# A change to a kernel

A Trainium2 kernel in Tile for eight cores. Each change is traced through the code before it is run; then its result is given, and at the end why.

## The inputs

From the reference program:

~~~python
D_MODEL = 2048
BATCH = 1
SEQ = 512
DEPTH = 1
CHUNK = 64
GDN_HEAD_DIM = 128
GDN_WIDTH = D_MODEL // 2
GDN_HEADS = GDN_WIDTH // GDN_HEAD_DIM
SC_WIDTH = D_MODEL - GDN_WIDTH
GDN_CONV = 4
SC_CONV = 3
FFN_CONV = 3
N_MEM = 256
XATTN_HEADS = 4
XATTN_HEAD_DIM = D_MODEL // XATTN_HEADS
D_FF = ((8 * D_MODEL // 3 + 255) // 256) * 256
N_MIX_IN = 4 * GDN_WIDTH + 2 * GDN_HEADS + 3 * SC_WIDTH
EPS = 1e-6
kernel_name = 'hybrid_gdn_shortconv_memxattn_convffn'
_drawn_inputs = setup_float32
def setup_float32(seed: int = 0) -> dict:
    key = jax.random.key(0)
    ks = jax.random.split(key, 24)
    L, D = DEPTH, D_MODEL
    out_scale = (3 * DEPTH) ** -0.5
    def normal(k, shape, std):
        return jax.random.normal(k, shape, jnp.float32) * std
    def gain(k, shape):
        return 1.0 + normal(k, shape, 0.02)
    dt = jnp.exp(jax.random.uniform(ks[6], (L, GDN_HEADS), jnp.float32,
                                    math.log(1e-3), math.log(1e-1)))
    return {
        'x': normal(ks[0], (BATCH, SEQ, D), 1.0),
        'mem': normal(ks[1], (BATCH, N_MEM, D), 1.0),
        'mix_norm': gain(ks[2], (L, D)),
        'w_mix_in': normal(ks[3], (L, D, N_MIX_IN), D ** -0.5),
        'gdn_conv': normal(ks[4], (L, GDN_CONV, 3 * GDN_WIDTH), GDN_CONV ** -0.5),
        'gdn_a_log': jnp.log(jax.random.uniform(ks[5], (L, GDN_HEADS), jnp.float32, 1.0, 16.0)),
        'gdn_dt_bias': dt + jnp.log(-jnp.expm1(-dt)),
        'gdn_out_norm': gain(ks[7], (L, GDN_HEAD_DIM)),
        'sc_conv': normal(ks[8], (L, SC_CONV, SC_WIDTH), SC_CONV ** -0.5),
        'w_mix_out': normal(ks[9], (L, D, D), D ** -0.5 * out_scale),
        'xattn_norm': gain(ks[10], (L, D)),
        'mem_norm': gain(ks[11], (L, D)),
        'w_xq': normal(ks[12], (L, D, D), D ** -0.5),
        'w_xk': normal(ks[13], (L, D, D), D ** -0.5),
        'w_xv': normal(ks[14], (L, D, D), D ** -0.5),
        'w_xo': normal(ks[15], (L, D, D), D ** -0.5 * out_scale),
        'ffn_norm': gain(ks[16], (L, D)),
        'w_ffn_up': normal(ks[17], (L, D, 2 * D_FF), D ** -0.5),
        'ffn_conv': normal(ks[18], (L, FFN_CONV, 2 * D_FF), FFN_CONV ** -0.5),
        'w_ffn_down': normal(ks[19], (L, D_FF, D), D_FF ** -0.5 * out_scale),
        'final_norm': gain(ks[20], (D,)),
    }
def setup_float32(seed=0):
    import zlib
    import numpy as np
    out = dict(_drawn_inputs(seed))
    spreads = {}
    factors = {'mix_norm': 3.627,
     'gdn_out_norm': 24.706,
     'xattn_norm': 8.0,
     'mem_norm': 8.0,
     'ffn_norm': 21.286,
     'final_norm': 8.252}
    for name, (base, spread) in spreads.items():
        noise = np.random.default_rng([zlib.crc32(name.encode()), seed]).standard_normal(out[name].shape)
        drawn = base * np.exp(spread * noise) if base else spread * noise
        out[name] = __import__('jax').numpy.asarray(drawn.astype(out[name].dtype))
    for name, factor in factors.items():
        out[name] = (out[name] * factor).astype(out[name].dtype)
    return out
def setup_inputs():
    return {k: jnp.asarray(v).astype(jnp.bfloat16) for k, v in setup_float32(0).items()}
~~~

## The kernel

This version passes the check below. Parts that the changes do not touch are left out, as marked.

~~~python
import numpy as np
import ml_dtypes
import concourse.tile as tile
import concourse.bass as bass
from concourse import mybir
AX = ("core_a", "core_b", "hbm")
ALU = mybir.AluOpType
AF = mybir.ActivationFunctionType
BF = mybir.dt.bfloat16
F32 = mybir.dt.float32
I32 = mybir.dt.int32
XYZ = mybir.AxisListType
G8 = [list(range(8))]
NW = 7
NX = 5
EPS = 1e-6
DFF = 5632
def input_shard_spec():
    return {
        "sc_conv": (None, None, AX),
        "w_mix_out": (None, None, AX),
        "xattn_norm": (None, AX),
        "ffn_norm": (None, AX),
        "final_norm": (AX,),
        "w_xk": (None, None, AX),
        "w_xv": (None, None, AX),
        "w_xo": (None, None, AX),
        "w_xq": (None, None, ("core_a", "core_b")),
        "w_ffn_down": (None, None, AX),
        "gdn_a_log": (None, AX),
        "gdn_dt_bias": (None, AX),
    }
def _tables():
    j = np.arange(128)[:, None]
    i = np.arange(128)[None, :]
    mats = [(i == j), (i >= j)]
    for m in range(7):
        b = 1 << m
        mats.append((j // (2 * b) == i // (2 * b)) & (j % (2 * b) < b) & (i % (2 * b) >= b))
    return np.stack([m.astype(np.float32) for m in mats], axis=1)
def kernel(tc, ins, outs):
    with tc.block(schedule_with_timeline_sim=True):
        _body(tc, ins, outs)
def _body(tc, ins, outs):
    nc = tc.nc
    V, S, T, D = nc.vector, nc.scalar, nc.tensor, nc.sync
# ... lines 47 to 51 left out
    pid = D.partition_id()
    vpid = V.partition_id()
    from contextlib import ExitStack, nullcontext
    es = ExitStack()
    sb = es.enter_context(tc.sbuf_pool(name="sb", bufs=1))
    pp = es.enter_context(tc.psum_pool(name="pp", bufs=1))
    def ps_mm(shape=(128, 512), dt=F32, nm="mm"):
        return pp.tile(list(shape), dt, tag="mm", bufs=3, name=nm)
    def ps_g(shape=(128, 512), dt=F32, nm="g"):
        return pp.tile(list(shape), dt, tag="g", bufs=3, name=nm)
    def ps_h(half, shape=(128, 512), dt=F32, nm="h"):
        return pp.tile(list(shape), dt, tag="h%d" % half, bufs=1, name=nm)
    def wt(shape, nm):
        return sb.tile(shape, BF, tag="W", bufs=NW, name=nm)
    nx = [0]
    def exchange(dst, src, rearrange=False):
        nx[0] += 1
        with tc.collective(replica_groups=G8, shared_outs=[dst], sems=1, stream="x%d" % (nx[0] % 4)) as cc:
            if rearrange:
                inc = cc.remote_dma_broadcast_einops(dst, src, remote_sem=cc.sems[0], rearrange="R p S f -> S p R f")
            else:
                inc = cc.remote_dma_broadcast_einops(dst, src, remote_sem=cc.sems[0], repeat="R p f -> S p R f")
            cc.wait_inc(cc.sems[0], inc, acquire=[dst])
    x = ins["x"][0]
    wm = ins["w_mix_in"][0].rearrange("(k p) n -> p k n", p=128)
    xv = x.rearrange("(a p) d -> p a d", p=128)
    xr = []
    wqkv = [wt([128, 8, 3, 128], "wqkv0"), wt([128, 8, 3, 128], "wqkv1")]
    wqs = wm[:, :, 0:3072].rearrange("p k (g c) -> p k g c", g=3)
    tbb = sb.tile([128, 9, 128], BF, name="tbb")
    tbf = sb.tile([128, 2, 128], F32, name="tbf")
    rows = sb.tile([128, 128], BF, name="rows")
    rowc = sb.tile([32, 128], BF, name="rowc")
    V.memset(rows[:], 0.0)
    V.memset(rowc[:], 0.0)
    rowm = sb.tile([32, 128], BF, name="rowm")
    P = nc.gpsimd
    ppid = P.partition_id()
    S.dma_start(out=tbb[:, 0:2, :], in_=tab_bf[:, 0:2, :])
    S.dma_start(out=rowm[0:16, :], in_=ins["mix_norm"][0].rearrange("(r c) -> r c", c=128))
    S.dma_start(out=rowm[16:32, :], in_=ins["mem_norm"][0].rearrange("(r c) -> r c", c=128))
    gcv = ins["gdn_conv"][0].rearrange("t (g c) -> t g c", g=3)
    fcv = ins["ffn_conv"][0]
    P.dma_start(out=tbf[:], in_=tab_f[:, :, :])
    for t4 in range(4):
        P.dma_start(out=rowc[3 * t4:3 * t4 + 3, :], in_=gcv[t4, :, bass.ds(ppid * 128, 128)])
    alog = sb.tile([128, 2], BF, name="alog")
    P.dma_start(out=alog[:, 0:1], in_=ins["gdn_a_log"][:, :].broadcast_to([128, 1]))
    P.dma_start(out=alog[:, 1:2], in_=ins["gdn_dt_bias"][:, :].broadcast_to([128, 1]))
    P.dma_start(out=rowc[12:15, :], in_=ins["sc_conv"][0])
    P.dma_start(out=rowc[15:16, :], in_=ins["gdn_out_norm"][:, :])
    P.dma_start(out=rows[47:49, :], in_=ins["xattn_norm"][0].rearrange("(r c) -> r c", c=128))
    P.dma_start(out=rows[49:51, :], in_=ins["ffn_norm"][0].rearrange("(r c) -> r c", c=128))
    for t3 in range(3):
        for gu in range(2):
            P.dma_start(out=rows[52 + 15 * gu + 5 * t3:57 + 15 * gu + 5 * t3, :],
                        in_=fcv[t3, bass.ds(ppid * 704 + gu * DFF, 640)].rearrange("(i c) -> i c", c=128))
    for gu in range(2):
        P.dma_start(out=rows[82:85, 64 * gu:64 * gu + 64], in_=fcv[:, bass.ds(ppid * 704 + gu * DFF + 640, 64)])
    P.dma_start(out=tbb[:, 2:9, :], in_=tab_bf[:, 2:9, :])
    wab = sb.tile([128, 16, 2, 8], BF, name="wab")
    def ldx(c):
        t = sb.tile([128, 4, 512], BF, tag="X", bufs=NX, name="xr")
        D.dma_start(out=t[:], in_=xv[:, :, c * 512:(c + 1) * 512])
        xr.append(t)
    def ldw(c):
        for k in range(4 * c, 4 * c + 4):
            D.dma_start(out=wqkv[k // 8][:, k % 8], in_=wqs[:, k, :, bass.ds(pid * 128, 128)])
    ldx(0)
    ldw(0)
    ldx(1)
    ldw(1)
    ldx(2)
    ldx(3)
    D.dma_start(out=wab[:].rearrange("p k g h -> p k (g h)"), in_=wm[:, :, 4096:4112])
    ldw(2)
    ldw(3)
    wzs = [wt([128, 8, 4, 128], "wzs0"), wt([128, 8, 4, 128], "wzs1")]
    for k in range(16):
        D.dma_start(out=wzs[k // 8][:, k % 8, 0, :], in_=wm[:, k, bass.ds(3072 + pid * 128, 128)])
    mraw = []
    for a in range(2):
        t = sb.tile([128, 2048], BF, tag="X", bufs=NX, name="mraw")
        D.dma_start(out=t[:], in_=ins["mem"][0, a * 128:(a + 1) * 128, :])
        mraw.append(t)
    def ldp(t, src, n):
        v = src.rearrange("(k p) n -> p k n", p=128)
        for i in range(4):
            D.dma_start(out=t[:, 4 * i:4 * i + 4, :], in_=v[:, 4 * i:4 * i + 4, :])
    wk = wt([128, 16, 256], "wk")
    ldp(wk, ins["w_xk"][0], 256)
    wv = wt([128, 16, 256], "wv")
    ldp(wv, ins["w_xv"][0], 256)
    for k in range(16):
        D.dma_start(out=wzs[k // 8][:, k % 8, 1:4, :],
                    in_=wm[:, k, 4112:7184].rearrange("p (g c) -> p g c", g=3)[:, :, bass.ds(pid * 128, 128)])
    ident = tbb[:, 0, :]
    NEG = tbb[:, 1, :]
    identf = tbf[:, 0, :]
    Uf = tbf[:, 1, :]
    onesb = sb.tile([128, 128], BF, name="onesb")
    onesf = sb.tile([128, 128], F32, name="onesf")
    V.memset(onesb[:], 1.0)
    V.memset(onesf[:], 1.0)
    cc_ = sb.tile([128, 4], F32, name="consts")
    V.memset(cc_[:, 0:1], EPS)
    V.memset(cc_[:, 1:2], 1.0)
    V.memset(cc_[:, 2:3], EPS * 512.0)
    V.memset(cc_[:, 3:4], float(np.log(512.0 ** -0.5)))
    eps_c, one_c, qeps_c, lsc_c = (cc_[:, i:i + 1] for i in range(4))
    col = sb.tile([128, 85], F32, name="col")
    mps = ps_g((128, 32), BF, "mps")
    T.transpose(mps[:], rowm[:], ident[0:32, 0:32])
    V.tensor_copy(col[:, 15:47], mps[:])
    RSH = ALU.logical_shift_right
    def rsq(dst, src, n, scale, eps, add=None, tag="rsq"):
        w = sb.tile([128, 4, 4], F32, tag=tag, bufs=2, name="rsq")
        v, y, t, hv = (w[:, i, 0:n] for i in range(4))
        if add is None:
            V.tensor_scalar(v, src, scale, eps, ALU.mult, ALU.add)
        else:
            V.scalar_tensor_tensor(v, src, scale, add, ALU.mult, ALU.add)
        yi, vi = w[:, 1, 0:n].bitcast(I32), w[:, 0, 0:n].bitcast(I32)
        V.tensor_scalar(yi, vi, 1, None, RSH)
        V.tensor_scalar(hv, v, -0.5, None, ALU.mult)
        V.tensor_scalar(yi, yi, -1, 0x5F3759DF, ALU.mult, ALU.add)
        for it in range(2):
            if n <= 2:
                for i in range(n):
                    V.tensor_scalar(t[:, i:i + 1], y[:, i:i + 1], y[:, i:i + 1], hv[:, i:i + 1], ALU.mult, ALU.mult)
            else:
                V.tensor_tensor(t, y, y, ALU.mult)
                V.tensor_tensor(t, t, hv, ALU.mult)
            V.scalar_tensor_tensor(dst if it == 1 else y, t, 1.5, y, ALU.add, ALU.mult)
        return v
    def after(inst, target):
        tc.add_manual_dep(inst.ins, target.ins.name,
                          mybir.DependencyInfo(mybir.DependencyClass.NoSync, mybir.DependencyReason.DATA),
                          reason="issue order")
        return inst
    def lnrs(dst, srcs, scale, biases, tmp, behind=None):
        o = 0
        for src, b in zip(srcs, biases):
            n = src.shape[-1]
            i_ = S.activation(tmp[:, o:o + n], src, AF.Ln, bias=b, scale=scale)
            if behind is not None:
                after(i_, behind)
            o += n
        return S.activation(dst, tmp[:, 0:o], AF.Exp, scale=-0.5)
    def cl(i):
        return col[:, i:i + 1]
    xT = [sb.tile([128, 8, 516], BF, tag="xT", bufs=2, name="xT%d" % i) for i in range(2)]
    def xTk(k):
        return xT[k // 8][:, k % 8, 0:512]
    ssq = sb.tile([128, 4, 4], F32, name="ssq")
    junk = sb.tile([128, 1024], BF, name="junk")
    V.memset(junk[:], 0.0)
    S.preload_act_table_set("natural_log_exp_and_others")
    wrm = ps_mm(nm="warm")
    for i in range(7):
        T.matmul(wrm[:], onesb[:], junk[:, 0:512], start=True, stop=True)
    ccp = ps_g((128, 32), BF, "ccp")
    bap = ps_h(0, (128, 8), F32, "bap")
    wabo = sb.tile([128, 16, 2], BF, name="wabo")
    def badot(k):
        for a in range(4):
            T.matmul(bap[:, 2 * a:2 * a + 2], xTk(k)[:, a * 128:(a + 1) * 128], wabo[:, k, :],
                     start=(k == 0 and a == 0), stop=(k == 15 and a == 3))
    qkv_ps = [ps_mm(nm="qkv%d" % g) for g in range(3)]
    def transp(c):
        for kk in range(4):
            k = 4 * c + kk
            tp = ps_g((128, 512), BF, "tp")
            for a in range(4):
                T.transpose(tp[:, a * 128:(a + 1) * 128], xr[c][:, a, kk * 128:(kk + 1) * 128], ident)
            if kk % 2 == 0:
                V.tensor_scalar(xTk(k), tp[:], cl(15 + k), None, ALU.mult)
            else:
                S.activation(xTk(k), tp[:], AF.Copy, scale=cl(15 + k))
    def squares(c):
        for a in range(4):
            if a < 2:
                S.activation(junk[:, 0:512], xr[c][:, a, :], AF.Square, accum_out=ssq[:, a, c:c + 1])
            else:
                V.scalar_tensor_tensor(junk[:, 512:1024], xr[c][:, a, :], 1.0, xr[c][:, a, :], ALU.mult, ALU.mult,
                                       accum_out=ssq[:, a, c:c + 1])
    def qkv(c):
        for k in range(4 * c, 4 * c + 4):
            for g in (1, 0, 2):
                T.matmul(qkv_ps[g][:], wqkv[k // 8][:, k % 8, g, :], xTk(k), start=(k == 0), stop=False)
    dgw = sb.tile([128, 15, 128], BF, name="dgw")
    transp(0)
    qkv(0)
    transp(1)
    squares(0)
    qkv(1)
    T.transpose(ccp[:], rowc[:], ident[0:32, 0:32])
    V.tensor_copy(col[:, 0:15], ccp[:, 0:15])
    V.tensor_scalar(col[:, 51:52], ccp[:, 15:16], 0.5, None, ALU.mult)
    for i in (1, 4, 7, 10, 0, 3, 6, 9, 2, 5, 8, 11, 12, 13, 14):
        nc.gpsimd.tensor_scalar(dgw[:, i, :], ident, cl(i), 0.5 if i < 12 else 1.0, ALU.mult, ALU.mult)
    transp(2)
    squares(1)
    squares(2)
    transp(3)
    squares(3)
    V.tensor_copy(wabo[:], wab[:, :, :, bass.ds(vpid, 1)].rearrange("p k g h -> p k (g h)"))
    for k in range(16):
        badot(k)
    for g in (1, 0, 2):
        for k in range(8, 16):
            T.matmul(qkv_ps[g][:], wqkv[k // 8][:, k % 8, g, :], xTk(k), start=False, stop=(k == 15))
    def rowbc(colap, n, nm, mk=ps_g):
        dg = sb.tile([128, n, 128], F32, tag="dgk" if n == 4 else "dg", bufs=1, name="dg_" + nm)
        for i in range(n):
            V.tensor_scalar(dg[:, i, :], identf, colap[:, i:i + 1], None, ALU.mult)
        ps = mk(nm="rb_" + nm)
        T.matmul(ps[:, 0:n * 128], onesf[:], dg[:].rearrange("p n c -> p (n c)"), start=True, stop=True)
        return ps[:, 0:n * 128]
    with tc.high_priority():
        rstd = sb.tile([128, 4], F32, name="rstd")
        V.tensor_reduce(rstd[:], ssq[:], XYZ.X, ALU.add)
        rl = sb.tile([128, 4], F32, name="rl")
        lnrs(rstd[:], [rstd[:]], 1.0 / 2048, [eps_c], rl)
        rb = rowbc(rstd[:], 4, "x")
        rbc = sb.tile([128, 512], F32, name="rbc")
        S.activation(rbc[:], rb, AF.Copy)
    lp = es.enter_context(tc.sbuf_pool(name="mid", bufs=1))
    es_g = ExitStack()
    gp = es_g.enter_context(tc.sbuf_pool(name="gdn", bufs=1))
    def gt(nm, dt=BF, shape=(128, 512), **kw):
        return gp.tile(list(shape), dt, name=nm, **kw)
    def c4(t):
        return t[:].rearrange("p (c i) -> p c i", c=4)
    def bc4(colap):
        return colap.unsqueeze(2).to_broadcast([128, 4, 128])
    hp = tc.high_priority
    with hp():
        sm = sb.tile([128, 72], F32, name="sm")
        def sv(i, n=4):
            return sm[:, i:i + n]
        ba = sm[:, 0:8].rearrange("p (a g) -> p a g", g=2)
        V.tensor_tensor(ba, bap[:].rearrange("p (a g) -> p a g", g=2), rstd[:].unsqueeze(2).to_broadcast([128, 4, 2]), ALU.mult)
        al = sb.tile([128, 2], F32, name="al")
        V.tensor_copy(al[:], alog[:])
        V.tensor_scalar(ba[:, :, 1], ba[:, :, 1], al[:, 1:2], None, ALU.add)
        negA = sb.tile([128, 1], F32, name="negA")
        S.activation(negA[:], al[:, 0:1], AF.Exp)
        sp = sm[:, 8:16].rearrange("p (a g) -> p a g", g=2)
        S.activation(sv(8, 8), sv(0, 8), AF.Abs)
        S.activation(sv(8, 8), sv(8, 8), AF.Exp, scale=-1.0)
        S.activation(sv(8, 8), sv(8, 8), AF.Ln, bias=one_c)
        V.scalar_tensor_tensor(sv(16), ba[:, :, 0], 0.0, sp[:, :, 0], ALU.min, ALU.subtract)
        S.activation(sv(16), sv(16), AF.Exp)
        V.scalar_tensor_tensor(sv(20), ba[:, :, 1], 0.0, sp[:, :, 1], ALU.max, ALU.add)
        V.tensor_scalar(sv(20), sv(20), negA[:, 0:1], -1.0, ALU.mult, ALU.mult)
        beta, gl_ = sv(16), sv(20)
# ... lines 309 to 317 left out
        gbm = ps_g(nm="gbm")
        T.matmul(gbm[:], ident, NEG.unsqueeze(1).to_broadcast([128, 4, 128]), start=True, stop=False)
        T.matmul(gbm[:], onesf[:], Ug[:].rearrange("p c i -> p (c i)"), start=False, stop=True)
        gbp = ps_g(nm="gbp")
# ... lines 322 to 335 left out
    pr_ = sb.tile([128, 516], BF, name="pr")
    with hp():
        for g in (1, 0, 2):
# ... lines 339 to 346 left out
            S.activation(th[:], cp[:], AF.Tanh)
            V.scalar_tensor_tensor(s[:], th[:], 1.0, cp[:], ALU.add, ALU.mult)
            sil[g] = s
        qs, ks, vs = sil
# ... lines 351 to 358 left out
        for c in range(4):
            T.matmul(kkp[:, c * 128:(c + 1) * 128], c4(ks)[:, c, :], c4(ks)[:, c, :], start=True, stop=True)
        V.tensor_scalar(sv(48), nkp[:], EPS, None, ALU.add)
        V.reciprocal(sv(44), sv(48))
        V.tensor_tensor(sv(44), sv(44), beta, ALU.mult)
        s1 = sv(44)
        AT = gt("AT", BF, (128, 4, 128))
        MT = {}
        def level(m, h, eng):
            MT[m, h] = gt("MT%d" % m, BF, (128, 2, 128), tag="MT%d" % m)
            eng.tensor_tensor(MT[m, h][:], AT[:, 2 * h:2 * h + 2, :],
                              tbb[:, 2 + m, :].unsqueeze(1).to_broadcast([128, 2, 128]), ALU.mult)
        for c in range(4):
            V.scalar_tensor_tensor(AT[:, c, :], kkp[:, c * 128:(c + 1) * 128], s1[:, c:c + 1], dTm[:, c, :], ALU.mult, ALU.mult)
        X, Y, tz = [], [], {}
        idb = ident.unsqueeze(1).to_broadcast([128, 2, 128])
        for m in range(1, 7):
            tz[m] = gt("tz%d" % m, BF, (128, 2, 128))
            nc.gpsimd.memset(tz[m][:], 0.0)
        for h in range(2):
            X.append(gt("X%d" % h, BF, (128, 2, 128)))
            Y.append(gt("Y%d" % h, BF, (128, 2, 128)))
        opr = []
        def operands():
# ... lines 383 to 388 left out
            for c in range(4):
                T.transpose(vp[:, c * 128:(c + 1) * 128], c4(vs)[:, c, :], ident)
            vr = gt("vr", BF, (128, 4, 128))
            for c in range(4):
                S.activation(vr[:, c, :], c4(vp)[:, c, :], AF.Copy, scale=irk[:, c:c + 1])
            knp = ps_g((128, 512), BF, "knp")
            for c in range(4):
                T.transpose(knp[:, c * 128:(c + 1) * 128], c4(ks)[:, c, :], ident)
            kg = gt("kg", BF, (128, 4, 128))
            kd = gt("kd", BF, (128, 4, 128))
            for c in range(4):
                S.activation(kg[:, c, :], c4(knp)[:, c, :], AF.Copy, scale=eg[:, c:c + 1])
            V.tensor_tensor(kd[:], c4(knp), bc4(ekd), ALU.mult)
            qkp = ps_g(nm="qkp")
# ... lines 403 to 411 left out
            nq = sv(52)
            V.tensor_scalar(nq, nqp[:], EPS, EPS * 128.0, ALU.add, ALU.mult)
            return vr, kg, kd, atT, qdT, nq, ns1
        def inverse(h):
            level(0, h, V)
            level(1, h, V)
            for m in range(2, 7):
                level(m, h, nc.gpsimd)
            def mk(n, nm, alt=1):
                return ps_g((128, n), F32, nm) if h == 0 else ps_h(alt, (128, n), F32, nm)
            m1 = mk(256, "m1")
            for c in range(2):
                T.matmul(m1[:, c * 128:(c + 1) * 128], MT[0, h][:, c, :], ident, start=True, stop=True)
            V.tensor_tensor(X[h][:], idb, m1[:].rearrange("p (c i) -> p c i", c=2), ALU.subtract)
            V.tensor_tensor(Y[h][:], idb, MT[0, h][:], ALU.subtract)
            for m in range(1, 7):
                b = 1 << m
                if h == 0 and m == 3:
                    opr.append(operands())
                def blk(t, half):
                    return t.rearrange("p c (n t b) -> p (c n) t b", t=2, b=b)[:, :, half, :]
                def blk1(t, half):
                    return t.rearrange("p (n t b) -> p n t b", t=2, b=b)[:, :, half, :]
                def cmp_(ps):
                    return ps.rearrange("p (n b) -> p n b", b=b)
                tp_ = mk(128, "t1")
                for c in range(2):
                    T.matmul(cmp_(tp_[:, c * 64:(c + 1) * 64]), MT[m, h][:, c, :], blk1(X[h][:, c, :], 0), start=True, stop=True)
                t1 = tz[m]
                S.activation(blk(t1[:], 0), cmp_(tp_[:]), AF.Copy, scale=-1.0)
                if m < 6:
                    xp = mk(128, "xp", 0)
                    for c in range(2):
                        T.matmul(cmp_(xp[:, c * 64:(c + 1) * 64]), Y[h][:, c, :], blk1(t1[:, c, :], 0), start=True, stop=True)
                    V.tensor_tensor(blk(X[h][:], 0), cmp_(xp[:]), blk(X[h][:], 0), ALU.add)
                yp = mk(128, "yp")
                for c in range(2):
                    T.matmul(cmp_(yp[:, c * 64:(c + 1) * 64]), t1[:, c, :], blk1(Y[h][:, c, :], 1), start=True, stop=True)
                V.tensor_tensor(blk(Y[h][:], 1), cmp_(yp[:]), blk(Y[h][:], 1), ALU.add)
        inverse(0)
        vr, kg, kd, atT, qdT, nq, ns1 = opr[0]
    inverse(1)
    memT = wt([128, 16, 256], "memT")
    for k4 in range(4):
        tp = ps_mm((128, 4, 256), BF, "mtp")
        for i in range(4):
            k = 4 * k4 + i
            for a in range(2):
                T.transpose(tp[:, i, a * 128:(a + 1) * 128], mraw[a][:, k * 128:(k + 1) * 128], ident)
        for i in range(4):
            k = 4 * k4 + i
            if i % 2:
                V.tensor_scalar(memT[:, k, :], tp[:, i, :], cl(31 + k), None, ALU.mult)
            else:
                S.activation(memT[:, k, :], tp[:, i, :], AF.Copy, scale=cl(31 + k))
    def proj(j):
        ps = ps_mm(nm="pj")
        for k in range(16):
            T.matmul(ps[:], wzs[k // 8][:, k % 8, j, :], xTk(k), start=(k == 0), stop=(k == 15))
        return ps
    zps = proj(0)
    V.tensor_tensor(zt[:], zps[:], rbc[:], ALU.mult)
    thz = gt("thz", F32, tag="f2k", bufs=2)
    tz_ = S.activation(thz[:], zt[:], AF.Tanh, scale=0.5)
    lnset = after(S.preload_act_table_set("natural_log_exp_and_others"), tz_)
    sz = gt("sz")
    V.scalar_tensor_tensor(sz[:], thz[:], 1.0, zt[:], ALU.add, ALU.mult)
    kr = sb.tile([128, 8, 512], BF, tag="KR", bufs=1, name="kr")
    vr2 = sb.tile([128, 8, 512], BF, tag="VR", bufs=1, name="vr2")
    mine = sb.tile([128, 4, 256], BF, tag="dgk", bufs=1, name="minekv")
    for i, w_ in enumerate((wk, wv)):
        for j in range(2):
            ps = ps_mm((128, 256), F32, "kv")
            for k in range(16):
                T.matmul(ps[:], w_[:, k, j * 128:(j + 1) * 128], memT[:, k, :], start=(k == 0), stop=(k == 15))
            S.activation(mine[:, 2 * i + j, :], ps[:], AF.Copy)
        exchange((kr, vr2)[i][:], mine[:, 2 * i:2 * i + 2, :].rearrange("p j s -> p (j s)"))
    msq = sb.tile([128, 4], F32, name="msq")
    mrs = sb.tile([128, 2], F32, name="mrs")
    for a in range(2):
        for e in range(2):
            S.activation(junk[:], mraw[a][:, e * 1024:(e + 1) * 1024], AF.Square, accum_out=msq[:, 2 * a + e:2 * a + e + 1])
    V.tensor_reduce(mrs[:], msq[:].rearrange("p (a e) -> p a e", e=2), XYZ.X, ALU.add)
    lnrs(mrs[:], [mrs[:]], 1.0 / 2048, [eps_c], msq, lnset)
    rbm = sb.tile([128, 256], F32, name="rbm")
    S.activation(rbm[:], rowbc(mrs[:], 2, "m", lambda nm: ps_mm(nm=nm)), AF.Copy)
    kh = sb.tile([128, 2, 512], BF, name="kh")
    V.tensor_tensor(kh[:].rearrange("p r (j m) -> p r j m", j=2),
                    kr[:].rearrange("p (h r) (j m) -> p h r j m", r=2, j=2)[:, bass.ds(vpid // 2, 1)].rearrange("p h r j m -> p (h r) j m"),
                    rbm[:].unsqueeze(1).unsqueeze(1).to_broadcast([128, 2, 2, 256]), ALU.mult)
    V.memset(pr_[:, 0:4], 0.0)
    scr = [None, None]
    def shortconv(h, mk):
        hs = slice(h * 256, h * 256 + 256)
        def proj(j):
            ps = mk((128, 256), F32, "pj")
            for k in range(16):
                T.matmul(ps[:], wzs[k // 8][:, k % 8, j, :], xTk(k)[:, hs], start=(k == 0), stop=(k == 15))
            t = sb.tile([128, 256], BF if j > 1 else F32, tag="sc%d" % j, bufs=1, name="sc%d" % j)
            V.tensor_tensor(t[:], ps[:], rbc[:, hs], ALU.mult)
            return t
        tc_, th_ = proj(2), proj(3)
        V.tensor_tensor(pr_[:, 4 + h * 256:260 + h * 256], tc_[:], th_[:], ALU.mult)
        tb_ = proj(1)
        cv = mk((128, 256), F32, "cv")
        for t3 in range(3):
            T.matmul(cv[:], dgw[:, 12 + t3, :], pr_[:, 2 + t3 + h * 256:258 + t3 + h * 256], start=(t3 == 0), stop=(t3 == 2))
        ysc = sb.tile([128, 256], BF, tag="ysc", bufs=2, name="ysc")
        V.tensor_tensor(ysc[:], tb_[:], cv[:], ALU.mult)
        t = sb.tile([128, 8, 256], BF, tag="SC", bufs=2, name="scr")
        exchange(t[:], ysc[:])
        scr[h] = t
    shortconv(0, ps_mm)
    shortconv(1, ps_mm)
    cps = ps_mm((128, 128), BF, "cps")
    T.transpose(cps[:, 0:85], rows[0:85, :], ident[0:85, 0:85])
    V.tensor_copy(col[:, 47:51], cps[:, 47:51])
    V.tensor_copy(col[:, 52:85], cps[:, 52:85])
    wmo = wt([128, 16, 256], "wmo")
    ldp(wmo, ins["w_mix_out"][0], 256)
    xown = sb.tile([128, 4, 256], BF, name="xown")
    D.dma_start(out=xown[:], in_=xv[:, :, bass.ds(pid * 256, 256)])
    wo = wt([128, 16, 256], "wo")
    ldp(wo, ins["w_xo"][0], 256)
    wq = [wt([128, 8, 512], "wq%d" % i) for i in range(2)]
    for i in range(2):
        for q in range(4):
            D.dma_start(out=wq[i][:, 2 * q:2 * q + 2, :],
                        in_=ins["w_xq"][0].rearrange("(k p) n -> p k n", p=128)[:, 8 * i + 2 * q:8 * i + 2 * q + 2, :])
    ygr = []
    gm = cl(51)
    wT = gt("wT", BF, (128, 4, 128))
    ost = gt("ost", F32, (128, 8))
    st8 = [None, None]
    ops = {}
    def scan(h):
# ... lines 548 to 554 left out
        V.tensor_tensor(ub[:], up_[:].rearrange("p (c i) -> p c i", c=2),
                        s1[:, 2 * h:2 * h + 2].unsqueeze(2).to_broadcast([128, 2, 128]), ALU.mult)
        S.activation(wT[:, 2 * h:2 * h + 2, :], wp_[:].rearrange("p (c i) -> p c i", c=2), AF.Copy)
        for c in (2 * h, 2 * h + 1):
            Sf, Sb = st8
            vn = gt("vn", BF, (128, 128), tag="vn", bufs=2)
            if c == 0:
                V.tensor_copy(vn[:], ub[:, 0, :])
            else:
                pw = ps_g((128, 128), F32, "pw")
                T.matmul(pw[:], wT[:, c, :], Sb[:], start=True, stop=True)
                V.scalar_tensor_tensor(vn[:], pw[:], ns1[:, c:c + 1], ub[:, c % 2, :], ALU.mult, ALU.add)
            if c < 3:
                pS = ps_g((128, 128), F32, "pS")
# ... lines 569 to 571 left out
                if c == 0:
                    V.tensor_copy(Sbn[:], pS[:])
                    S.activation(Sfn[:], pS[:], AF.Copy)
                else:
                    V.scalar_tensor_tensor(Sbn[:], Sf[:], egl[:, c:c + 1], pS[:], ALU.mult, ALU.add)
                    V.scalar_tensor_tensor(Sfn[:], Sf[:], egl[:, c:c + 1], pS[:], ALU.mult, ALU.add)
                st8[:] = Sfn, Sbn
            o_ps = ps_g((128, 128), F32, "o")
# ... lines 580 to 583 left out
    def scanout(h):
        for c in (2 * h, 2 * h + 1):
            so = gt("so", BF, (128, 128), tag="so", bufs=2)
            S.activation(so[:], ops[c][:], AF.Square, accum_out=ost[:, c:c + 1])
        lnrs(ost[:, 4 + 2 * h:6 + 2 * h], [ost[:, 2 * h + c:2 * h + c + 1] for c in range(2)], 1.0 / 128,
             [nq[:, 2 * h + c:2 * h + c + 1] for c in range(2)], gt("lno", F32, (128, 2), tag="lno", bufs=2), lnset)
        yt = ps_g((128, 256), BF, "yt")
        for c in (2 * h, 2 * h + 1):
            on = gt("on", BF, (128, 128), tag="on", bufs=2)
            V.tensor_scalar(on[:], ops[c][:], ost[:, 4 + c:5 + c], None, ALU.mult)
            T.transpose(yt[:, (c % 2) * 128:(c % 2 + 1) * 128], on[:], ident)
        yg = gt("yg", BF, (128, 256), tag="yg", bufs=2)
        V.scalar_tensor_tensor(yg[:], yt[:], gm, sz[:, h * 256:(h + 1) * 256], ALU.mult, ALU.mult)
        yr = sb.tile([128, 8, 256], BF, tag="X", bufs=NX, name="ygr")
        exchange(yr[:], yg[:])
        ygr.append(yr)
    for f, h in ((scan, 0), (scanout, 0), (scan, 1), (scanout, 1)):
        with hp():
            f(h)
    x1f = lp.tile([128, 2, 512], F32, name="x1f")
    x2b = lp.tile([128, 2, 512], BF, name="x2b")
    mo = {}
    def mixsc(h):
        ps = ps_h(h, (128, 2, 256), F32, "mo")
        mo[h] = ps
        for ct in range(2):
            for a in range(2):
                T.matmul(ps[:, ct, a * 128:(a + 1) * 128], xown[:, 2 * h + a, ct * 128:(ct + 1) * 128], ident, start=(ct + a == 0), stop=False)
            for k in range(8):
                T.matmul(ps[:, ct, :], wmo[:, 8 + k, ct * 128:(ct + 1) * 128], scr[h][:, k, :], start=False, stop=False)
# ... lines 614 to 617 left out
    def mixout(h):
        mine = lp.tile([128, 8, 129], F32, tag="big4", bufs=2, name="mx1")
        mb = mine[:].bitcast(BF).rearrange("p s f -> p s f")
        m4 = mb[:, :, 0:256].rearrange("p (hd par) (ct s) -> p hd par ct s", par=2, ct=2)
        sq = lp.tile([128, 2, 256], BF, tag="sq%d" % h, bufs=1, name="sq1")
# ... lines 623 to 626 left out
        par = [mo[h][:, ct, :].rearrange("p (par s) -> p par s", par=2) for ct in range(2)]
        S.activation(m4[:, 3, :, 0, :], par[0], AF.Copy, scale=cl(47))
        V.tensor_scalar(m4[:, 3, :, 1, :], par[1], cl(48), None, ALU.mult)
        S.activation(sq[:], mo[h][:], AF.Square)
        V.tensor_copy(mb[:, 0:6, 0:256].rearrange("p (hd par) f -> p hd par f", par=2),
                      mb[:, 6:8, 0:256].unsqueeze(1).to_broadcast([128, 3, 2, 256]))
        sp_ = (ps_g if h else ps_mm)((128, 2), F32, "sq1p")
        for a in range(2):
            for ct in range(2):
                T.matmul(sp_[:, a:a + 1], sq[:, ct, a * 128:(a + 1) * 128], onesb[:, 0:1], start=(ct == 0), stop=(ct == 1))
        V.tensor_copy(mine[:, :, 128].rearrange("p (hd par) -> p hd par", par=2), sp_[:].unsqueeze(1).to_broadcast([128, 4, 2]))
        rv = sb.tile([128, 8, 129], F32, tag="X", bufs=NX, name="x1r")
        exchange(rv[:], mine[:], rearrange=True)
        x1rv[h] = rv
        V.tensor_copy(x1f[:, :, h * 256:(h + 1) * 256], mo[h][:])
    with hp():
        mixout(0)
    Bm = sb.tile([128, 8, 256], BF, name="Bm")
    def fold(hds):
        for hd in hds:
            for st in range(2):
                ps = ps_mm((128, 256), F32, "bm")
                for kd4 in range(4):
                    r, j = 2 * hd + kd4 // 2, kd4 % 2
                    T.matmul(ps[:], vr2[:, r, j * 256 + st * 128:j * 256 + st * 128 + 128], wo[:, 4 * hd + kd4, :],
                             start=(kd4 == 0), stop=(kd4 == 3))
                S.activation(Bm[:, 2 * hd + st, :], ps[:], AF.Copy, scale=mrs[:, st:st + 1])
    fold((0,))
    with hp():
        mixout(1)
    def attend(h):
        rv = x1rv[h]
        rb_ = rv[:].bitcast(BF).rearrange("p s f -> p s f")
        st = lp.tile([128, 8], F32, tag="st", bufs=2, name="st")
        V.tensor_reduce(st[:, 0:1], rv[:, :, 128], XYZ.X, ALU.add)
        lnrs(st[:, 1:2], [st[:, 0:1]], 0.25, [qeps_c], st[:, 6:7], lnset)
        qp = (ps_g if h else ps_mm)((128, 512), F32, "qp")
        for dt in range(4):
            for k in range(16):
                qlast[h] = T.matmul(qp[:, dt * 128:(dt + 1) * 128], wq[k // 8][:, k % 8, dt * 128:(dt + 1) * 128],
                         rb_[:, k // 2, (k % 2) * 128:(k % 2) * 128 + 128], start=(k == 0), stop=(k == 15))
        qT = lp.tile([128, 4, 128], BF, tag="qT", bufs=2, name="qT")
        S.activation(qT[:], qp[:].rearrange("p (d s) -> p d s", d=4), AF.Copy)
        sp_ = (ps_g if h else ps_mm)((128, 256), F32, "sc")
        for dt in range(4):
            T.matmul(sp_[:], qT[:, dt, :], kh[:, dt // 2, (dt % 2) * 256:(dt % 2) * 256 + 256], start=(dt == 0), stop=(dt == 3))
        V.tensor_reduce(st[:, 2:3], sp_[:], XYZ.X, ALU.max)
        V.tensor_scalar(st[:, 3:4], st[:, 2:3], st[:, 1:2], -1.0, ALU.mult, ALU.mult)
        pe = lp.tile([128, 256], F32, tag="pe", bufs=1, name="pe")
        S.activation(pe[:], sp_[:], AF.Exp, bias=st[:, 3:4], scale=st[:, 1:2], accum_out=st[:, 4:5])
        V.reciprocal(st[:, 5:6], st[:, 4:5])
        pn = lp.tile([128, 256], BF, tag="pn", bufs=2, name="pn")
        V.tensor_scalar(pn[:], pe[:], st[:, 5:6], None, ALU.mult)
        tp = ps_h(h, (128, 256), BF, "ptp")
        for s2 in range(2):
            T.transpose(tp[:, s2 * 128:(s2 + 1) * 128], pn[:, s2 * 128:(s2 + 1) * 128], ident)
        pm = lp.tile([128, 256], BF, tag="pm", bufs=2, name="pm")
        V.tensor_copy(pm[:], tp[:])
        pv = sb.tile([128, 8, 256], BF, tag="X", bufs=NX, name="prv")
        exchange(pv[:], pm[:])
        return pv
    def outproj(h, pv):
        hs = slice(h * 256, (h + 1) * 256)
        mine = lp.tile([128, 258], F32, tag="mx2", bufs=2, name="mx2")
        mb = mine[:].bitcast(BF)
        sq = lp.tile([128, 2, 256], BF, tag="sq%d" % h, bufs=1, name="sq2")
        rv = sb.tile([128, 2064], F32, tag="xT", bufs=2, name="x2r")
        parts = [rv[:, 0:1024].rearrange("p (r f) -> p r f", r=8), rv[:, 1024:2064].rearrange("p (r f) -> p r f", r=8)]
        for ct in range(2):
            ps = (ps_g if h else ps_mm)((128, 256), F32, "pb")
            for e in range(8):
                hd, s2 = e // 2, e % 2
                T.matmul(ps[:], Bm[:, e, ct * 128:(ct + 1) * 128], pv[:, 2 * hd:2 * hd + 2, s2 * 128:(s2 + 1) * 128],
                         start=(e == 0), stop=(e == 7))
            V.tensor_tensor(x2b[:, ct, hs], ps[:], x1f[:, ct, hs], ALU.add)
            V.tensor_scalar(mb[:, ct * 256:(ct + 1) * 256], x2b[:, ct, hs], cl(49 + ct), None, ALU.mult)
            S.activation(sq[:, ct, :], x2b[:, ct, hs], AF.Square)
# ... lines 704 to 741 left out
    def lhs_up(gu, i, k):
        if i < 4:
            return wg[i // 2, gu][:, k, (i % 2) * 128:(i % 2) * 128 + 128]
        if i == 4:
            return wc[k // 8][:, k % 8, 256 * gu:256 * gu + 128]
        return wc[k // 8][:, k % 8, 128:256]
    wfb = fp.tile([128, 256], BF, name="wfb")
    D.dma_start(out=wfb[:], in_=ins["final_norm"][:].unsqueeze(0).broadcast_to([128, 256]))
    halo = fp.tile([128, 11, 2], BF, name="halo")
    V.memset(halo[:], 0.0)
    grv, gmrv = [], []
    for h in range(2):
        rv = x2rv[h]
        rbs = [p_.bitcast(BF) for p_ in rv]
        with hp():
            st = fp.tile([128, 2], F32, tag="st2", bufs=2, name="st2")
            V.tensor_reduce(st[:], rv[1][:, :, 128:130].rearrange("p r a -> p a r"), XYZ.X, ALU.add)
            if h == 0:
                lnrs(st[:], [st[:]], 1.0 / 2048, [eps_c], fp.tile([128, 2], F32, name="st2l"), lnset)
# ... lines 761 to 763 left out
            rf = fp.tile([128, 256], F32, tag="rf", bufs=2, name="rf")
            S.activation(rf[:], rp, AF.Copy)
        gS = [fp.tile([128, 2, 256], BF, tag="gS%d" % i, bufs=1, name="gS%d" % i) for i in range(3)]
        V.memset(gS[2][64:128, 1, :], 0.0)
        if h == 0:
            gR = [sb.tile([128, 8, 512], BF, tag="KR", bufs=1, name="g0r"), sb.tile([128, 8, 512], BF, tag="VR", bufs=1, name="g1r"),
                  fp.tile([128, 8, 512], BF, name="g2r")]
        else:
            gR = [wt([128, 8, 512], "g0r"), fp.tile([128, 8, 512], BF, name="g1r"),
                  sb.tile([128, 8, 512], BF, tag="xT", bufs=2, name="g2r")]
        grv.append(gR)
        def conv_tile(gu, i, row):
# ... lines 776 to 779 left out
            u = fp.tile([128, 258], BF, tag="u", bufs=3, name="u")
# ... lines 781 to 785 left out
            c = fp.tile([128, 256], F32, tag="c", bufs=4, name="c")
# ... lines 787 to 791 left out
        for i in range(5):
            cg = conv_tile(0, i, 52 + i)
            sg = fp.tile([128, 256], BF, tag="sg", bufs=2, name="sg")
# ... lines 795 to 800 left out
        sg = fp.tile([128, 256], BF, tag="sg", bufs=2, name="sgm")
        lsilu = S.activation(sg[0:64, :], cm[0:64, :], AF.Silu)
        mu = fp.tile([128, 256], F32, tag="mu", bufs=1, name="mu")
# ... lines 804 to 806 left out
        gc_ = fp.tile([128, 4, 256], BF, tag="gcomb", bufs=2, name="gcomb")
# ... lines 808 to 813 left out
        D.dma_start(out=wd[r // 3][:, (r % 3) * 5:(r % 3) * 5 + 5, :],
                    in_=wdv[r * 704:r * 704 + 640, :].rearrange("(t p) n -> p t n", p=128))
    for r2 in range(2):
        D.dma_start(out=wd[2][64 * r2:64 * r2 + 64, 10:14, :],
                    in_=wdv.rearrange("(j r q) n -> r q j n", j=4, r=2)[r2, 640:704, :, :])
# ... lines 819 to 822 left out
        ps = ps_mm((128, c1 - c0), F32, nm)
# ... lines 824 to 833 left out
    for a in range(4):
        st = fp.tile([128, 2], F32, tag="st3", bufs=2, name="st3")
        ot = lp.tile([128, 8, 256], BF, tag="big4", bufs=2, name="ot")
        if a < 3:
            ps = down(a, 0, 256, "dn")
            om = fp.tile([128, 129], F32, tag="om", bufs=2, name="om")
            V.tensor_tensor(om[:].bitcast(BF)[:, 0:256], ps[:], wfb[:], ALU.mult)
            S.activation(junk[:, 0:256], ps[:], AF.Square, accum_out=om[:, 128:129])
            rv = sb.tile([128, 8, 129], F32, tag="X", bufs=NX, name="orv")
# ... lines 843 to 850 left out
        om = [fp.tile([128, 64], F32, name="om0"), fp.tile([128, 66], F32, name="om1")]
        rv = [sb.tile([128, 8, 64], F32, tag="X", bufs=NX, name="orv0"), sb.tile([128, 8, 66], F32, tag="X", bufs=NX, name="orv1")]
# ... lines 853 to 867 left out
~~~

## The check

Each version is built for the chip and then run in the instruction-level simulator with its race detector on. The run must end, and the outputs must be finite and agree with the reference within bounds. A version can fail by a data race, a semaphore race, a deadlock, NaN or inf, wrong values, a read of memory that it has not written, or a refusal by the build. The simulator fills memory that was never written with NaN and refuses most reads of bytes that still belong to an earlier tile. Tile gives a tile its slot at its first write; tiles of one tag take their slots in the order in which the code first writes them, while other ready work may be reordered; a deadlock over slots is found when the kernel is built.

## Change 1, to the kernel above

~~~diff
--- before.py
+++ after.py
@@ -22,6 +22,8 @@
         "xattn_norm": (None, AX),
         "ffn_norm": (None, AX),
         "final_norm": (AX,),
+        "mem": (None, None, AX),
+        "mem_norm": (None, AX),
         "w_xk": (None, None, AX),
         "w_xv": (None, None, AX),
         "w_xo": (None, None, AX),
@@ -89,7 +91,7 @@
     ppid = P.partition_id()
     S.dma_start(out=tbb[:, 0:2, :], in_=tab_bf[:, 0:2, :])
     S.dma_start(out=rowm[0:16, :], in_=ins["mix_norm"][0].rearrange("(r c) -> r c", c=128))
-    S.dma_start(out=rowm[16:32, :], in_=ins["mem_norm"][0].rearrange("(r c) -> r c", c=128))
+    S.dma_start(out=rowm[16:18, :], in_=ins["mem_norm"][0].rearrange("(r c) -> r c", c=128))
     gcv = ins["gdn_conv"][0].rearrange("t (g c) -> t g c", g=3)
     fcv = ins["ffn_conv"][0]
     P.dma_start(out=tbf[:], in_=tab_f[:, :, :])
@@ -121,6 +123,8 @@
     ldw(0)
     ldx(1)
     ldw(1)
+    mown = sb.tile([128, 2, 256], BF, tag="X", bufs=NX, name="mown")
+    D.dma_start(out=mown[:], in_=ins["mem"][0].rearrange("(a p) c -> p a c", p=128))
     ldx(2)
     ldx(3)
     D.dma_start(out=wab[:].rearrange("p k g h -> p k (g h)"), in_=wm[:, :, 4096:4112])
@@ -129,11 +133,6 @@
     wzs = [wt([128, 8, 4, 128], "wzs0"), wt([128, 8, 4, 128], "wzs1")]
     for k in range(16):
         D.dma_start(out=wzs[k // 8][:, k % 8, 0, :], in_=wm[:, k, bass.ds(3072 + pid * 128, 128)])
-    mraw = []
-    for a in range(2):
-        t = sb.tile([128, 2048], BF, tag="X", bufs=NX, name="mraw")
-        D.dma_start(out=t[:], in_=ins["mem"][0, a * 128:(a + 1) * 128, :])
-        mraw.append(t)
     def ldp(t, src, n):
         v = src.rearrange("(k p) n -> p k n", p=128)
         for i in range(4):
@@ -250,6 +249,19 @@
     V.tensor_scalar(col[:, 51:52], ccp[:, 15:16], 0.5, None, ALU.mult)
     for i in (1, 4, 7, 10, 0, 3, 6, 9, 2, 5, 8, 11, 12, 13, 14):
         nc.gpsimd.tensor_scalar(dgw[:, i, :], ident, cl(i), 0.5 if i < 12 else 1.0, ALU.mult, ALU.mult)
+    memT = wt([128, 8, 512], "memT")
+    kmine = sb.tile([128, 258], F32, name="kmine")
+    mT = sb.tile([128, 2, 256], BF, tag="dg", bufs=1, name="mT")
+    mtp = ps_h(1, (128, 2, 256), BF, "mtp")
+    for j in range(2):
+        for a in range(2):
+            T.transpose(mtp[:, j, a * 128:(a + 1) * 128], mown[:, a, j * 128:(j + 1) * 128], ident)
+    for j in range(2):
+        V.tensor_scalar(mT[:, j, :], mtp[:, j, :], cl(31 + j), None, ALU.mult)
+    exchange(memT[:], mT[:].rearrange("p j s -> p (j s)"))
+    for a in range(2):
+        V.scalar_tensor_tensor(junk[:, 512:768], mown[:, a, :], 1.0, mown[:, a, :], ALU.mult, ALU.mult,
+                               accum_out=kmine[:, 256 + a:257 + a])
     transp(2)
     squares(1)
     squares(2)
@@ -451,19 +463,6 @@
         inverse(0)
         vr, kg, kd, atT, qdT, nq, ns1 = opr[0]
     inverse(1)
-    memT = wt([128, 16, 256], "memT")
-    for k4 in range(4):
-        tp = ps_mm((128, 4, 256), BF, "mtp")
-        for i in range(4):
-            k = 4 * k4 + i
-            for a in range(2):
-                T.transpose(tp[:, i, a * 128:(a + 1) * 128], mraw[a][:, k * 128:(k + 1) * 128], ident)
-        for i in range(4):
-            k = 4 * k4 + i
-            if i % 2:
-                V.tensor_scalar(memT[:, k, :], tp[:, i, :], cl(31 + k), None, ALU.mult)
-            else:
-                S.activation(memT[:, k, :], tp[:, i, :], AF.Copy, scale=cl(31 + k))
     def proj(j):
         ps = ps_mm(nm="pj")
         for k in range(16):
@@ -476,28 +475,31 @@
     lnset = after(S.preload_act_table_set("natural_log_exp_and_others"), tz_)
     sz = gt("sz")
     V.scalar_tensor_tensor(sz[:], thz[:], 1.0, zt[:], ALU.add, ALU.mult)
-    kr = sb.tile([128, 8, 512], BF, tag="KR", bufs=1, name="kr")
+    krx = sb.tile([128, 8, 258], F32, tag="KR", bufs=1, name="kr")
+    kr = krx[:].bitcast(BF)[:, :, 0:512]
     vr2 = sb.tile([128, 8, 512], BF, tag="VR", bufs=1, name="vr2")
-    mine = sb.tile([128, 4, 256], BF, tag="dgk", bufs=1, name="minekv")
+    mine = sb.tile([128, 2, 256], BF, tag="dgk", bufs=1, name="minev")
+    kb = kmine[:].bitcast(BF)
     for i, w_ in enumerate((wk, wv)):
         for j in range(2):
             ps = ps_mm((128, 256), F32, "kv")
             for k in range(16):
-                T.matmul(ps[:], w_[:, k, j * 128:(j + 1) * 128], memT[:, k, :], start=(k == 0), stop=(k == 15))
-            S.activation(mine[:, 2 * i + j, :], ps[:], AF.Copy)
-        exchange((kr, vr2)[i][:], mine[:, 2 * i:2 * i + 2, :].rearrange("p j s -> p (j s)"))
-    msq = sb.tile([128, 4], F32, name="msq")
+                T.matmul(ps[:], w_[:, k, j * 128:(j + 1) * 128], memT[:, k // 2, (k % 2) * 256:(k % 2) * 256 + 256],
+                         start=(k == 0), stop=(k == 15))
+            S.activation(mine[:, j, :] if i else kb[:, j * 256:(j + 1) * 256], ps[:], AF.Copy)
+        if i:
+            exchange(vr2[:], mine[:].rearrange("p j s -> p (j s)"))
+        else:
+            exchange(krx[:], kmine[:])
     mrs = sb.tile([128, 2], F32, name="mrs")
-    for a in range(2):
-        for e in range(2):
-            S.activation(junk[:], mraw[a][:, e * 1024:(e + 1) * 1024], AF.Square, accum_out=msq[:, 2 * a + e:2 * a + e + 1])
-    V.tensor_reduce(mrs[:], msq[:].rearrange("p (a e) -> p a e", e=2), XYZ.X, ALU.add)
+    msq = sb.tile([128, 2], F32, name="msq")
+    V.tensor_reduce(mrs[:], krx[:, :, 256:258].rearrange("p r a -> p a r"), XYZ.X, ALU.add)
     lnrs(mrs[:], [mrs[:]], 1.0 / 2048, [eps_c], msq, lnset)
     rbm = sb.tile([128, 256], F32, name="rbm")
     S.activation(rbm[:], rowbc(mrs[:], 2, "m", lambda nm: ps_mm(nm=nm)), AF.Copy)
     kh = sb.tile([128, 2, 512], BF, name="kh")
     V.tensor_tensor(kh[:].rearrange("p r (j m) -> p r j m", j=2),
-                    kr[:].rearrange("p (h r) (j m) -> p h r j m", r=2, j=2)[:, bass.ds(vpid // 2, 1)].rearrange("p h r j m -> p (h r) j m"),
+                    kr.rearrange("p (h r) (j m) -> p h r j m", r=2, j=2)[:, bass.ds(vpid // 2, 1)].rearrange("p h r j m -> p (h r) j m"),
                     rbm[:].unsqueeze(1).unsqueeze(1).to_broadcast([128, 2, 2, 256]), ALU.mult)
     V.memset(pr_[:, 0:4], 0.0)
     scr = [None, None]
~~~

### Trace

1. The hunks in order.
 - Shard spec: `mem` and `mem_norm` are split eight ways on their last axis, so each core holds 256 of 2048 columns.
 - `rowm` load: the second DMA goes from `rowm[16:32]` to `rowm[16:18]`.
 - `mown` [128,2,256] BF is a new tile of tag X between `xr1` and `xr2`; one DMA fills it. The two `mraw` tiles of tag X go.
 - Early block: `memT` [128,8,512] (tag W), `kmine` [128,258] F32, `mT` (tag dg), `mtp` (PSUM tag h1), four transposes, two scalings, `exchange(memT)`, and two sums of squares into `kmine[:, 256:258]`.
 - The old 16-block `memT` build goes.
 - K/V: `krx` [128,8,258] F32 in tag KR with a bf16 view `kr`; `mine` shrinks to [128,2,256]; the K exchange carries the sums. `msq` is [128,2], and `mrs` reduces `krx[:, :, 256:258]`.

2. Shapes of the sharded inputs. `ins["mem"][0]` is [256,256]; `"(a p) c -> p a c"` with p=128 gives [128,2,256], matching `mown`. `ins["mem_norm"][0]` has 256 elements; `"(r c) -> r c"` with c=128 gives [2,128], matching `rowm[16:18, :]`. Both DMAs have legal shapes.

3. Who writes `rowm` before it is read? The tile is `sb.tile([32, 128], BF, name="rowm")`. The memsets beside it are `V.memset(rows[:], 0.0)` and `V.memset(rowc[:], 0.0)`; neither names `rowm`. Its writers are the DMA into `rowm[0:16, :]` and, now, the DMA into `rowm[16:18, :]`. Before the change 16+16 = 32 rows were filled. Now 16+2 = 18 are, and partitions 18 to 31 have no writer. Could an omitted line write them? The span at lines 47 to 51 precedes the creation of the tile, and everything between its creation and the transpose is printed. No write exists.

4. Does anything read those 14 rows? `T.transpose(mps[:], rowm[:], ident[0:32, 0:32])` takes all of `rowm[:]`, a 32-partition operand. The read covers the whole tile, so partitions 18 to 31 are read unwritten on every core and on every schedule. Dependency tracking cannot help, because there is no producer to wait for.

5. Could the read be harmless? Afterwards `V.tensor_copy(col[:, 15:47], mps[:])` copies all 32 columns, so unwritten content reaches `col[:, 33:47]` if the transpose merely moves elements. Remaining uses in that range are `cl(15 + k)` for k=0..15, columns 15 to 30, and `cl(31 + j)` for j=0,1, columns 31 and 32. Columns 33 to 46 have no printed consumer. If the PE forms `in.T @ identity` arithmetically, as the Trainium skill's TensorE page describes the transpose, NaN times 0 would spoil columns 15 to 32 too. In either case the transpose and the copy have consumed bytes that were never written, and the check names such a read as a failure. The finding stands whether or not the final outputs would be finite.

6. Tag W order. First writes go wqkv0, wqkv1, wzs0, wzs1, wk, wv, memT: seven tiles in NW=7 slots, as before. `memT` is 8·512·2 = 8192 bytes, the same as 16·256·2. No earlier occupant has to leave, so moving it up does not create a slot wait.

7. Tag X order. It is now xr0, xr1, mown, xr2, xr3: five tiles in five slots. The sixth, `ygr` for h=0, reuses the slot of `xr0`, whose readers `transp(0)`, `squares(0)` come long before. `mown` is last read by the sums of squares in the early block. No cycle appears here.

8. Tag dg and h1. `mT` is 2·256·2 = 1024 bytes, as is the later `dg_m` of 2·128·4. `mT` is read by the memT exchange, which finishes before the K matmuls, and `dg_m` comes after K. `mtp` is 1024 bytes, under one 2 KiB bank; its next tenant in tag h1 is in `inverse(1)`, after both `V.tensor_scalar(mT[:, j, :], mtp[:, j, :], ...)`. PSUM stays at 3+3+1+1 = 8 banks.

9. Do block numbers match? Core r contributes columns 256r to 256r+255, so block k = 2r+j is at `memT[:, r, j*256:...]`. The matmul reads `memT[:, k // 2, (k % 2) * 256:...]`: k=0 gives (0,0), k=7 gives (3,256), k=15 gives (7,256). These agree, and `w_[:, k]` covers rows 128k onward. The gains `cl(31)`, `cl(32)` come from `rowm` rows 16 and 17, which are the local ones.

10. K payload. `kmine` viewed as BF has 516 elements; `kb[:, 0:512]` fills F32 columns 0 to 255, and the accumulators fill 256 and 257. All 258 are written before `exchange(krx[:], kmine[:])`. `krx` viewed as BF is [128,8,516], cut to 512, matching the old `kr` layout. Reducing over r sums eight 256-column partial sums to 2048 columns, matching `1.0 / 2048`. This part closes.

11. Engine rules and space. The new V instructions use SBUF or one PSUM input; the scratch `junk[:, 512:768]` is only a dump. `kmine` adds 1056 bytes (1032, padded to a multiple of 32) and KR 64 per partition; the total cannot be formed from the printed code.

12. Weighing. The exchange, the slots and the K payload hold on the printed lines. The certain fault is the narrowed load of `rowm` against a full-width transpose with no memset, met near the start on all cores before any other suspect. It is forecast as a read of never-written memory. NaN reported on the way is the neighbouring form of the same fault.

Verdict before the run: it reads memory that it has not written, or goes out of bounds (chance of passing: 6 in 100).

### Result

The version produced NaN or inf.

~~~text
concourse.bass_interp.WorkerFailure: Worker process crashed during simulation: 1 (exit code 1), 2 (exit code 1), 3 (exit code 1), 4 (exit code 1), 5 (exit code 1), 6 (exit code 1), 7 (exit code 1), 8 (exit code 1)
Worker 1 raised bass_rust.NonfiniteError: mps_222 has 1792 nan elements, 43.75%
(The other workers' errors are in this exception's `raised`, and on stderr.)
~~~

## Trying a fix

Steps 3 to 5 found this fault: 1792 elements of `mps_222` are 128 partitions times the 14 unwritten rows of `rowm`, and 14/32 is 43.75%. All 32 rows need content; a memset beside those of `rows` and `rowc` supplies it and keeps the narrowed load.

~~~diff
--- before.py
+++ after.py
@@ -88,4 +88,5 @@
     V.memset(rowc[:], 0.0)
     rowm = sb.tile([32, 128], BF, name="rowm")
+    V.memset(rowm[:], 0.0)
     P = nc.gpsimd
     ppid = P.partition_id()
~~~

The memset writes all 32 rows, and both loads follow it as overlapping writes, so rows 18 to 31 stay zero and `mps` is finite. No space is added. The remaining risk is a second fault behind this early stop: the `memT` exchange, the K payload with its sums, or the left-out users of tags `dg` and `h1`. The printed slots, block numbers and counts agree, so a pass is likely. Chance of passing: 87 in 100.

The patched version passed the check.

The run confirms that filling the missing rows lets change 1 pass the check; it was not run on a chip. The patch cures the fault and keeps the sharding. "All 32 rows need content" holds only while the transpose takes all of `rowm`; narrowing that transpose and the copy into `col` to 18 would be another way. With the patch both `rowm` loads now wait for a Vector memset.

## Why change 1 failed

By the check's stated rule, memory that was never written is NaN, and a wait can only order a read behind a writer that exists. Before the change the load into `rowm[16:32, :]` filled the rows that the missing memset left open, so the full-width transpose was safe.

On a chip the 14 columns would hold what the stale bytes gave, and no printed line uses them; if the transpose merely moves elements there too, then on the printed lines only the checker objects.

The trace in hindsight. The forecast of failure and its cause were right, but not its class: the verdict named a read of unwritten memory, and the result was NaN or inf. Step 5 left open whether NaN times 0 would "spoil columns 15 to 32 too"; the message settles that for the simulator, since its count leaves no NaN for the other 18 columns. Step 12's "neighbouring form of the same fault" is the form that the report took.

Step 8's "which finishes before the K matmuls" is not supported: `wait_inc` with `acquire=[dst]` covers arrivals in `memT`, not this core's sends out of `mT`. The pass of the patched version shows no race there, but not that this order is the reason. The block numbers of step 9 and the payload of step 10 agree with the pass.

To carry over. When an input becomes sharded and the load that fills a tile shrinks, check every read of that tile that reaches past the smaller load, such as a full-width transpose, for rows that nothing now writes.
